# A change to a kernel

A Trainium2 kernel in Tile. Each change is traced through the code before it is run; then its result is given, and at the end why.

## The inputs

From the reference program:

~~~python
D_MODEL = 1024
BATCH = 1
SEQ = 2048
DEPTH = 1
DEC_BATCH = 8
DEC_SEQ = 1
PAST_LEN = 16384
PAGE_SIZE = 128
N_META = 16
POOL_WIDTH = D_MODEL // 2
POOL_WINDOWS = (2, 4, 8, 16)
POOL_GROUPS = len(POOL_WINDOWS)
POOL_GROUP_IN = POOL_WIDTH // POOL_GROUPS
POOL_GROUP_OUT = D_MODEL // POOL_GROUPS
POOL_HIST = max(POOL_WINDOWS) - 1
SSM_WIDTH = D_MODEL // 2
SSM_GROUP_CH = 16
SSM_GROUPS = SSM_WIDTH // SSM_GROUP_CH
SSM_STATE = 64
D_FF = 2816
CONV_W = 3
RMS_EPS = 1e-6
DT_MIN = 1e-3
DT_MAX = 1e-1
IN_COLS = POOL_WIDTH + SSM_WIDTH + 2 * D_MODEL
kernel_name = "hybrid_pool_s5_convffn_decode_step"
_first_inputs = setup_inputs
_narrow_inputs = setup_inputs
~~~

The reference program's inputs, by name, type and shape:

~~~text
x_prompt: float32 [1, 2048, 1024]
x_sample: float32 [8, 1, 1024]
state_pool: float32 [1, 8, 15, 512]
state_ssm_re: float32 [1, 8, 32, 64]
state_ssm_im: float32 [1, 8, 32, 64]
state_conv: float32 [1, 8, 2, 2816]
meta_tokens: float32 [16, 1024]
norm1_g: float32 [1, 1024]
w_in: float32 [1, 1024, 3072]
pool_w: float32 [1, 4, 128, 256]
pool_scale: float32 [1, 1024]
ssm_A_re: float32 [1, 32, 64]
ssm_A_im: float32 [1, 32, 64]
ssm_log_dt: float32 [1, 32]
ssm_B_re: float32 [1, 32, 64, 16]
ssm_B_im: float32 [1, 32, 64, 16]
ssm_C_re: float32 [1, 32, 16, 64]
ssm_C_im: float32 [1, 32, 16, 64]
ssm_D: float32 [1, 512]
w_glu: float32 [1, 512, 2048]
w_out: float32 [1, 1024, 1024]
norm2_g: float32 [1, 1024]
w_up: float32 [1, 1024, 5632]
conv_w: float32 [1, 3, 2816]
conv_b: float32 [1, 2816]
w_down: float32 [1, 2816, 1024]
norm_f_g: float32 [1024]
~~~

## The kernel

This version passes the check below. Parts that the changes do not touch are left out, as marked.

~~~python
import math
from contextlib import ExitStack
import concourse.bass as bass
import concourse.tile as tile
from concourse import mybir
from concourse.masks import make_identity
from concourse._compat import with_exitstack
F32 = mybir.dt.float32
F32R = mybir.dt.float32r
BF16 = mybir.dt.bfloat16
I32 = mybir.dt.int32
AF = mybir.ActivationFunctionType
ALU = mybir.AluOpType
MUL, ADD, SUB, MAX = ALU.mult, ALU.add, ALU.subtract, ALU.max
PSUM = bass.MemoryType.PSUM
DRAM = bass.MemoryType.DRAM
P = 128
D = 1024
KT = 8
DFF = 2816
NF = 22
NMETA = 16
NS = 8
EPS = 1e-6
G = 32
TC = 8
NCH = 258
UC = 16 + NCH
YC = 8 + NCH
MAGIC = 12582912.0
PIECES = [(0, 280), (280, 664), (664, 1048), (1048, 1432), (1432, 1816), (1816, 2072)]
PARTS = [(0, 1), (2, 3, 4, 5)]
SKIP = 14
NG = 2072 - SKIP
GP_PIECES = [(0, 266), (266, 650), (650, 1034), (1034, 1418), (1418, 1802), (1802, 2058)]
# ... lines 36 to 41 stand in the diff
    return math.ldexp(round(math.ldexp(m, n)), e - n)
INV2PI = 0.15915494309189535
C1 = _bits(INV2PI, 12)
C2 = _bits(INV2PI - C1, 12)
C3 = INV2PI - C1 - C2
LN2H = _bits(math.log(2.0), 12)
LN2L = math.log(2.0) - LN2H
@with_exitstack
def hybrid_kernel(ctx, tc, x_prompt, x_sample, state_pool, state_re, state_im, state_conv, meta,
                  norm1_g, w_in, pool_w, pool_scale, A_re, A_im, log_dt, B_re, B_im, C_re, C_im,
                  ssm_D, w_glu, w_out, norm2_g, w_up, conv_w, conv_b, w_down, norm_f_g,
                  y_p, y_s, pool_p, re_p, im_p, conv_p, pool_s, re_s, im_s, conv_s,
                  dbg=None, stop=None):
    nc = tc.nc
    V, S, T, GP = nc.vector, nc.scalar, nc.tensor, nc.gpsimd
    dma, gdma = nc.sync.dma_start, nc.gpsimd.dma_start
# ... lines 58 to 60 left out
    w_in, w_glu, w_out, w_up, w_down = w_in[0], w_glu[0], w_out[0], w_up[0], w_down[0]
    pool_w = pool_w[0]
    def pool(name, bufs=1, space=None, side=None):
        kw = dict(name=name, bufs=bufs)
        if space is not None:
            kw["space"] = space
        if side is not None:
            kw["side"] = side
        if space is not DRAM:
            kw["reuse_waits"] = "tile"
        return tc.tile_pool(**kw)
    const = ctx.enter_context(pool("const"))
    wctx = ctx.enter_context(ExitStack())
    wpool = wctx.enter_context(pool("wpool", side="right"))
    psum = ctx.enter_context(pool("psum", space=PSUM))
    dram = ctx.enter_context(pool("dram", space=DRAM))
    def bank(tag, name):
        return psum.tile([P, 512], F32, tag=tag, name=name, bufs=4)
    U1 = dram.tile([512, TC, UC], F32, name="U1")
    Y1 = dram.tile([512, TC, YC], F32, name="Y1")
    UP = dram.tile([512, 16 + 2064], F32, name="UP")
    PD = dram.tile([D, NG], F32, name="PD")
    GS = dram.tile([D, NG], F32, name="GS")
    TZ = dram.tile([G, P, P], F32, name="TZ")
# ... lines 85 to 91 stand in the diff
    colv = const.tile([P, 112], F32, name="colv")
    c_scale, c_cb, c_cw = 16, 24, 46
    warm = const.tile([P, 1], F32, name="warm")
    S.activation(warm, ident[:, 0:1], AF.Square)
    def col(i):
        return colv[:, i:i + 1]
    def split(raw, hi, lo, eng=None):
        S.copy(hi, raw)
        return (eng or V).tensor_tensor(lo, raw, hi.bitcast(F32), op=SUB)
    def load_w(srcs, name):
        raw = wpool.tile([P, 1024], F32, tag="raw", name=f"raw_{name}", bufs=2)
        hi = wpool.tile([P, 1024], F32R, tag="whi", name=f"whi_{name}", bufs=3)
        lo = wpool.tile([P, 1024], F32R, tag="wlo", name=f"wlo_{name}", bufs=3)
        n = 0
        for a, k, src in srcs:
            c = src.shape[-1]
            dst = raw[:, 0:k * (1024 // k)].rearrange("p (k c) -> p k c", k=k)[:, :, a:a + c]
            dma(dst, src)
        split(raw, hi, lo)
        return hi, lo
    def mm3(ps, wh, wl, xh, xl, start, stop):
        T.matmul(ps, wh, xh, start=start, stop=False)
        T.matmul(ps, wh, xl, start=False, stop=False)
        T.matmul(ps, wl, xh, start=False, stop=stop)
    def rest_parts(x, src, r):
        S.copy(x[:, :, 0:r], src)
        V.tensor_tensor(x[:, :, 32:32 + r], src, x[:, :, 0:r].bitcast(F32), op=SUB)
    def rest_products(ps, x, wh, wl, start, stop):
        if not stop:
            T.matmul(ps[0:64, :], x, wh, start=start, stop=False)
        T.matmul(ps[0:32, :], x[:, 0:32], wl, start=False, stop=False)
        if stop:
            T.matmul(ps[0:64, :], x, wh, start=False, stop=True)
    def rest_add(pl, x, ps, r, name):
        t = pl.tile([32, 512], F32, tag="rest", name=f"rest_{name}", bufs=1)[0:r]
        S.copy(t, ps[32:32 + r, :])
        V.tensor_tensor(x, ps[0:r, :], x, op=ADD)
        V.tensor_tensor(x, t, x, op=ADD)
    def rsqrt(pl, out, ss, n, name):
        v = pl.tile([P, 8], F32, tag="rs_v", name=f"rv_{name}", bufs=2)[:, :n]
        h = pl.tile([P, 8], F32, tag="rs_h", name=f"rh_{name}", bufs=2)[:, :n]
        t = pl.tile([P, 8], F32, tag="rs_t", name=f"rt_{name}", bufs=2)[:, :n]
        iy = pl.tile([P, 8], I32, tag="rs_i", name=f"ri_{name}", bufs=2)[:, :n]
        V.tensor_scalar(v, ss, 1.0 / D, EPS, op0=MUL, op1=ADD)
        V.tensor_scalar(h, v, -0.5, None, op0=MUL)
        V.tensor_scalar(iy, v.bitcast(I32), 1, None, op0=ALU.logical_shift_right)
# ... lines 138 to 143 left out
    def transpose_split(src, m, hi, lo, off, name):
        for q in range(2):
            ps = bank("B", f"ptr_{name}_{q}")
            v = ps.rearrange("p (k c) -> p k c", k=4)
            for k in range(4):
                kt = 4 * q + k
                T.transpose(v[:, k, 0:m], src[0:m, kt * P:(kt + 1) * P], ident[0:m, 0:m])
            dst = hi[:, 4 * q:4 * q + 4, off:off + m]
            S.copy(dst, v[:, :, 0:m])
            V.tensor_tensor(lo[:, 4 * q:4 * q + 4, off:off + m], v[:, :, 0:m], dst.bitcast(F32), op=SUB)
    gsc = ctx.enter_context(ExitStack())
    h1pool = gsc.enter_context(pool("h1pool"))
    evac = gsc.enter_context(pool("evac"))
    h0ctx = ExitStack()
    h0pool = h0ctx.enter_context(pool("h0pool"))
    hT = []
    for j, (a, b) in enumerate(PIECES):
        hp = h0pool if j in PARTS[0] else h1pool
        hT.append((hp.tile([P, KT, b - a], F32R, name=f"hTh{j}"), hp.tile([P, KT, b - a], F32R, name=f"hTl{j}")))
    usp = evac.tile([P, 4, NS], F32, name="usp")
    ssum = evac.tile([P, 4, NS], F32, name="ssum")
    psamp = evac.tile([16, 512], F32, name="psamp")
    xctx = ExitStack()
    xpool = xctx.enter_context(pool("xpool", side="right"))
    g1B = xpool.tile([P, D], F32, name="g1B")
    def norm_piece(j):
        a, b = PIECES[j]
        tiles = []
        off = 0
        if j == 0:
            tiles.append((0, 24, None))
            off = 24
        while off < b - a:
            tiles.append((off, P, a + off - 24))
            off += P
        ss = xpool.tile([P, 4], F32, tag="ss", name=f"ss_{j}", bufs=2)
        rs = xpool.tile([P, 4], F32, tag="rs", name=f"rs_{j}", bufs=2)
        xs = []
        if j == 0:
            V.memset(ss[:, 0:1], 1.0)
        for i, (o, m, p0) in enumerate(tiles):
            xt = xpool.tile([P, D], F32, tag="xt", name=f"xt_{j}_{i}", bufs=4)
            if p0 is None:
# ... lines 187 to 189 left out
            else:
                dma(xt, x_prompt[p0:p0 + P, :])
            junk = xpool.tile([P, D], BF16, tag="junk", name=f"junk_{j}_{i}", bufs=1)
            S.activation(junk[0:m], xt[0:m], AF.Square, accum_out=ss[0:m, i:i + 1])
            xs.append(xt)
        if j == 0:
            dma(g1B, norm1_g[0].partition_broadcast(P))
        rsqrt(xpool, rs[:, 0:len(tiles)], ss[:, 0:len(tiles)], len(tiles), f"n1_{j}")
        for i, (o, m, p0) in enumerate(tiles):
# ... lines 199 to 203 left out
    def proj(ps, w, j, skip=0):
        hi, lo = w
        xh, xl = hT[j]
# ... lines 207 to 212 left out
    def u_ssm(m, j, w):
# ... lines 214 to 228 left out
        else:
            nch = n // TC
            c0 = 16 + (a - 8) // TC
# ... lines 232 to 234 left out
    def u_pool(m, j, w):
# ... lines 236 to 240 left out
        rows = UP[m * P:(m + 1) * P, :]
# ... lines 242 to 262 left out
    vrow = xpool.tile([P, P], F32, tag="sr", name="vrow", bufs=2)
# ... lines 264 to 281 left out
    for r0 in range(0, 352, P):
        n = min(P, 352 - r0)
        sr = xpool.tile([P, P], F32, tag="sr", name=f"sr_{r0}", bufs=2)
# ... lines 285 to 308 left out
    def pool_d(g, j):
# ... lines 310 to 317 left out
        while step < w:
            nxt = gpool.tile([P, 400], F32, tag=f"s{step % 3}", name=f"s_{g}_{j}_{step}", bufs=1)
            lo = 2 * step - 1
# ... lines 321 to 335 left out
    def gate_pool(g, part):
        pr = gpool.tile([P, 256], F32, tag="pwr", name=f"pwr_{g}_{part}", bufs=1)
        ph = gpool.tile([P, 256], F32R, tag="pwh", name=f"pwh_{g}_{part}", bufs=2)
        pl = gpool.tile([P, 256], F32R, tag="pwl", name=f"pwl_{g}_{part}", bufs=2)
# ... lines 340 to 342 left out
        for j in PARTS[part]:
# ... lines 344 to 346 left out
            for i in range(2):
# ... lines 348 to 355 left out
                c0 = a + skip - SKIP
                nc.scalar.dma_start(PD[m * P:(m + 1) * P, c0:c0 + n], sg[:, 0:n])
                yield
    def gate_ssm(m, part):
        w = w_in_tile(16 + m, f"gs{part}_{m}")
        for j in PARTS[part]:
# ... lines 362 to 368 left out
            c0 = a + skip - SKIP
# ... lines 370 to 384 left out
    def ssm_setup():
# ... lines 386 to 395 left out
        for i, dst in enumerate((lr, li)):
# ... lines 397 to 415 left out
        dt, th, mg = t32("dt"), t32("th"), t32("mg")
        exp(dt, ld)
        V.tensor_tensor(th, li, dt, op=MUL)
        V.tensor_tensor(er, lr, dt, op=MUL)
# ... lines 420 to 422 left out
        R = tp.tile([P, G, 9], F32, name="R")
# ... lines 424 to 430 left out
        tl, A, s, ph, pl = t32("tl"), t32("A"), t32("s"), t32("ph"), t32("pl")
        V.tensor_copy(thr, th)
        tH = thr.bitcast(F32)
        V.tensor_tensor(tl, th, tH, op=SUB)
# ... lines 435 to 438 left out
        V.tensor_scalar(A, tH, C1, None, op0=MUL)
        frac(A, er)
        V.tensor_scalar(s, th, C3, None, op0=MUL)
        V.scalar_tensor_tensor(s, tl, C2, s, op0=MUL, op1=ADD)
        V.scalar_tensor_tensor(s, tH, C2, s, op0=MUL, op1=ADD)
        V.scalar_tensor_tensor(s, tl, C1, s, op0=MUL, op1=ADD)
        V.tensor_scalar(ph, A, 768.0, None, op0=ADD)
        V.tensor_scalar(ph, ph, 768.0, None, op0=SUB)
        V.tensor_tensor(A, A, ph, op=SUB)
        V.tensor_tensor(pl, A, s, op=ADD)
        ph8, pl8 = t32("ph8"), t32("pl8")
        V.tensor_scalar(ph8, ph, 8.0, None, op0=MUL)
        frac(ph8, er)
        V.tensor_scalar(pl8, pl, 8.0, None, op0=MUL)
# ... lines 453 to 489 left out
        V.tensor_tensor(den, lr, lr, op=MUL)
        V.tensor_tensor(t, li, li, op=MUL)
        V.tensor_tensor(den, den, t, op=ADD)
        V.reciprocal(den, den)
        V.tensor_scalar(nr, ar, 1.0, None, op0=SUB)
        V.tensor_tensor(qr, nr, lr, op=MUL)
        V.tensor_tensor(t, ai, li, op=MUL)
        V.tensor_tensor(qr, qr, t, op=ADD)
        V.tensor_tensor(qr, qr, den, op=MUL)
        V.tensor_tensor(qi, ai, lr, op=MUL)
        V.tensor_tensor(t, nr, li, op=MUL)
        V.tensor_tensor(qi, qi, t, op=SUB)
        V.tensor_tensor(qi, qi, den, op=MUL)
# ... lines 503 to 509 left out
        V.tensor_tensor(cr, cr, ct, op=SUB)
        V.tensor_tensor(ci, Y[:, :, 1:9], qrb, op=MUL)
        V.tensor_tensor(ct, X[:, :, 1:9], qib, op=MUL)
        V.tensor_tensor(ci, ci, ct, op=ADD)
# ... lines 514 to 523 left out
        for c in range(2):
            rows = slice(c * P, (c + 1) * P)
# ... lines 526 to 541 left out
        V.tensor_tensor(AH, AH, hs, op=ADD)
# ... lines 543 to 550 left out
        for _ in gate_ssm(m, 0):
            pass
    for g in range(4):
        for _ in gate_pool(g, 0):
# ... lines 555 to 557 left out
    BA = wk.tile([P, G, 16], F32, name="BA")
# ... lines 559 to 561 left out
    for dst, src in ((BA, B_re), (BB, B_im)):
        for i in range(2):
            dma(dst[i * 64:(i + 1) * 64], src[0].rearrange("g n p -> n g p"))
    for dst, src in ((CA, C_re), (CB, C_im)):
# ... lines 566 to 573 left out
    def wt(g, shape, tag, bufs=1):
        return wk.tile(shape, F32, tag=tag, name=f"{tag}_{g}", bufs=bufs)
# ... lines 576 to 579 left out
        GP.tensor_tensor(dst, dst, t, op=op)
# ... lines 581 to 619 left out
        V.tensor_tensor(cosT, c1, c2, op=MUL)
        V.tensor_tensor(tt, s1, s2, op=MUL)
        V.tensor_tensor(cosT, cosT, tt, op=SUB)
        tu = wt(g, [P, 17, 16], "tu")
        GP.tensor_tensor(sinT, s1, c2, op=MUL)
        GP.tensor_tensor(tu, c1, s2, op=MUL)
        GP.tensor_tensor(sinT, sinT, tu, op=ADD)
        h.update(u=u, tp=tp_, kc=kc, co=cosT.rearrange("p a b -> p (a b)")[:, 0:NCH], si=sinT.rearrange("p a b -> p (a b)")[:, 0:NCH])
    def ssm_states(g):
        h = held[g]
        u, co, si = h["u"], h.pop("co"), h.pop("si")
# ... lines 631 to 639 left out
        V.tensor_tensor(ga, pc, co, op=MUL)
        turned(gb, pc)
        V.tensor_tensor(ga, ga, gb, op=SUB)
# ... lines 643 to 653 left out
        py = bank("B", f"pyo_{g}")
# ... lines 655 to 687 left out
    for c in range(2):
        rows = slice(c * P, (c + 1) * P)
# ... lines 690 to 710 left out
    def z_piece(j):
# ... lines 712 to 715 left out
        c0 = 10 + (a + o - 10) // TC
# ... lines 717 to 736 left out
    def glu(i, w, js):
        wh, wl = w
        for j in js:
# ... lines 740 to 756 left out
            GP.tensor_tensor(m[:, 0:n], m[:, 0:n], gt[:, 0:n], op=MUL)
# ... lines 758 to 760 left out
    for i, _ in enumerate(units):
# ... lines 762 to 766 left out
    wo = octx.enter_context(pool("wo"))
    zs = zctx.enter_context(pool("zs", side="right"))
    zy = zctx.enter_context(pool("zy2", side="right"))
    wo_ = [[wo.tile([P, KT, 512], F32R, name=f"wo{n}0") for n in "hl"]]
    wo.tile([P, 64], F32, name="wo_gap")
    wo_.append([wo.tile([P, KT, 512], F32R, name=f"wo{n}1") for n in "hl"])
    def w_out_tile(i):
        raw = zs.tile([P, D], F32, tag="raw", name=f"wor_{i}", bufs=2)
        dma(raw, w_out[i * P:(i + 1) * P, :])
        for h in range(2):
            split(raw[:, 512 * h:512 * (h + 1)], wo_[h][0][:, i, :], wo_[h][1][:, i, :])
# ... lines 778 to 783 left out
    for i in range(2, KT):
        glu(i, glu_w(i), range(6))
        w_out_tile(i - 2)
    for i in range(6, KT):
# ... lines 788 to 791 left out
    upA = fctx.enter_context(pool("upA", side="right"))
    bctx = ExitStack()
    bpool = bctx.enter_context(pool("bpool", side="right"))
    nctx = ExitStack()
    ost = nctx.enter_context(pool("ost", side="right"))
    osc = nctx.enter_context(pool("osc", side="right"))
    pctx = ExitStack()
    osm = pctx.enter_context(pool("osm", side="right"))
    MGv = [t.rearrange("(k p) c -> p k c", p=P) for t in MG]
    H2v = H2.rearrange("(k p) c -> p k c", p=P)
    g2B = osc.tile([P, D], F32, name="g2B")
    begun, last_add = [], [None]
    me = osm.tile([P, KT, 64], F32R, name="me")
    V.memset(me.bitcast(F32), 0.0)
    def later(dst, src):
        with tc.issue_after(begun[0]):
            return dma(dst, src)
    def out_products(j):
        a, b = GP_PIECES[j]
        tiles = col_tiles(j)
        ss = osc.tile([P, 4], F32, tag="ss", name=f"oss_{j}", bufs=2)
        rs = osc.tile([P, 4], F32, tag="rs", name=f"ors_{j}", bufs=2)
        if j == 0:
            V.memset(ss[:, 0:1], 1.0)
        x2 = []
        for t, (o, r, p0) in enumerate(tiles):
            mt = osm.tile([P, KT, P], F32, tag="mt", name=f"mt_{j}_{t}", bufs=4)
            m = mt[:, :, 0:r]
            if p0 is None:
                begun.append(dma(m, MGv[j][:, :, o:o + r]).ins)
            else:
                later(m, MGv[j][:, :, o:o + r])
            if p0 is None:
                rest_parts(me, m, r)
            else:
                mh = osm.tile([P, KT, P], F32R, tag="mh", name=f"mh_{j}_{t}", bufs=2)
                ml = osm.tile([P, KT, P], F32R, tag="ml", name=f"ml_{j}_{t}", bufs=2)
                split(m, mh, ml)
            xt = osc.tile([P, D], F32, tag="x2", name=f"x2_{j}_{t}", bufs=4)
            if p0 is None:
                later(xt[0:8], x_sample)
                later(xt[8:10], meta[14:16, :])
            else:
                later(xt, x_prompt[p0:p0 + P, :])
            x2.append(xt)
            acc = [bank("A", f"po_{j}_{t}_{h}") for h in range(2)]
            if p0 is None:
                for h in range(2):
                    for k in range(KT):
                        rest_products(acc[h], me[:, k, :], wo_[h][0][:, k, :], wo_[h][1][:, k, :], k == 0, k == KT - 1)
                    rest_add(ost, xt[0:r, h * 512:(h + 1) * 512], acc[h], r, f"o{h}")
            else:
                for h in range(2):
                    for k in range(KT):
                        wH, wL = wo_[h][0][:, k, :], wo_[h][1][:, k, :]
                        T.matmul(acc[h], mh[:, k, :], wH, start=k == 0, stop=False)
                        T.matmul(acc[h], mh[:, k, :], wL, start=False, stop=False)
                        T.matmul(acc[h], ml[:, k, :], wH, start=False, stop=k == KT - 1)
                    c = slice(h * 512, (h + 1) * 512)
                    last_add[0] = V.tensor_tensor(xt[:, c], acc[h], xt[:, c], op=ADD)
            dma(X2D[a + o:a + o + r, :], xt[0:r])
            jk = osc.tile([P, D], BF16, tag="junk", name=f"ojk_{j}_{t}", bufs=1)
            S.activation(jk[0:r], xt[0:r], AF.Square, accum_out=ss[0:r, t:t + 1])
        return ss, rs, x2
    def out_norm(j, ss, rs, x2):
        a = GP_PIECES[j][0]
        tiles = col_tiles(j)
        if j == 0:
# ... lines 860 to 866 stand in the diff
            V.scalar_tensor_tensor(xs[0:r], x2[t][0:r], rs[0:r, t:t + 1], g2B[0:r], op0=MUL, op1=MUL)
            ht = ost.tile([P, KT, P], F32, tag="ht", name=f"ht_{j}_{t}", bufs=2)
            for q in range(2):
                ps = bank("B", f"pn2_{j}_{t}_{q}")
                v = ps.rearrange("p (k c) -> p k c", k=4)
# ... lines 872 to 880 stand in the diff
            return bpool.tile([P, 4, NH], F32, tag="B", name=f"{name}_{s}", bufs=5)
        b11, b21, b12, b22, t = bt("b11"), bt("b21"), bt("b12"), bt("b22"), bt("bt")
        for dst, k0, c in ((b11, 0, c0), (b12, 0, c0 + NH), (b22, 4, c0 + NH), (b21, 4, c0)):
            dma(dst, H2v[:, k0:k0 + 4, c:c + NH])
        ops = {}
        made = []
        def sp(key, src):
            i = SLOTS[(7 * s + len(ops)) % 8]
            x = (xe if i == 7 else xc).tile([P, 2, 4, NH], F32R, tag=f"x{i}", name=f"x{key}_{s}", bufs=1)
            split(src, x[:, 0], x[:, 1], GP if s == 0 and key in (2, 5) else V)
            ops[key] = (x[:, 0], x[:, 1])
        GP.tensor_tensor(t, b12, b11, op=SUB)
        GP.tensor_tensor(b12, b22, b12, op=SUB)
        def make(key):
            if key in ops:
                return ops[key]
            if key == 6:
                made.append(V.tensor_tensor(b11, b22, t, op=SUB))
            if key == 4:
                GP.tensor_tensor(b11, b21, b11, op=SUB)
            sp(key, {1: b11, 6: b11, 7: b12, 5: t, 3: b22, 4: b11, 2: b21}[key])
            return ops[key]
        make.made = made
        return make
    def w_ops(s, f):
        r1 = upA.tile([P, KT, P], F32, tag="r", name=f"wr1_{s}_{f}", bufs=4)
        r2 = upA.tile([P, KT, P], F32, tag="r", name=f"wr2_{s}_{f}", bufs=4)
        later(r1, w_up[:, f * P:(f + 1) * P].rearrange("(k p) c -> p k c", p=P))
        later(r2, w_up[:, DFF + f * P:DFF + (f + 1) * P].rearrange("(k p) c -> p k c", p=P))
        ops = {}
        def sp(key, src):
            hi = fw.tile([P, 4, P], F32R, tag="wh", name=f"wh{key}_{s}_{f}", bufs=9)
            lo = fw.tile([P, 4, P], F32R, tag="wl", name=f"wl{key}_{s}_{f}", bufs=9)
            split(src, hi, lo)
            ops[key] = (hi, lo)
        def st(name):
            return upA.tile([P, 4, P], F32, tag=name, name=f"w{name}_{s}_{f}", bufs=2)
        a11, a12, a21, a22 = r1[:, 0:4, :], r1[:, 4:8, :], r2[:, 0:4, :], r2[:, 4:8, :]
        s2, s3, s4 = st("S2"), st("S3"), st("S4")
        GP.tensor_tensor(s3, a11, a21, op=SUB)
        s1 = a21
        GP.tensor_tensor(s1, a21, a22, op=ADD)
        GP.tensor_tensor(s2, s1, a11, op=SUB)
        GP.tensor_tensor(s4, a12, s2, op=SUB)
        srcs = {1: a11, 6: s2, 7: s3, 5: s1, 3: s4, 4: a22, 2: a12}
        def make(key):
            if key not in ops:
                sp(key, srcs[key])
            return ops[key]
        return make
    def ft(tag, name, bufs=1):
        return fs.tile([P, NH], F32, tag=tag, name=name, bufs=bufs)
    def up(s, f, X, W):
        n = 2 * NH
        nm = f"{s}_{f}"
        pr = {}
        for key in ORDER:
            p_ = psum.tile([P, 512], F32, tag="AB"[key % 2], name=f"pu{key}_{nm}", bufs=4)
            for k in range(4):
                mm3(p_[:, 0:NH], W[key][0][:, k, :], W[key][1][:, k, :], X[key][0][:, k, :], X[key][1][:, k, :], k == 0, k == 3)
            pr[key] = p_[:, 0:NH]
        g = fs.tile([P, n + 2], F32, tag="g", name=f"g_{nm}", bufs=2)
        v = fs.tile([P, n], F32, tag="v", name=f"v_{nm}", bufs=2)
        off = 0 if s == 0 else 2
        if s:
            GP.tensor_copy(g[:, 0:2], hist[:, :, f])
        s1, s16, t, s5 = ft("s1", f"s1_{nm}"), ft("s16", f"s16_{nm}"), ft("t", f"t_{nm}"), ft("s5", f"s5_{nm}")
        S.copy(s1, pr[1])
        V.tensor_tensor(g[:, off:off + NH], pr[2], s1, op=ADD)
        V.tensor_tensor(s16, pr[6], s1, op=ADD)
        S.copy(s5, pr[5])
        V.tensor_tensor(s1, pr[5], s16, op=ADD)
        V.tensor_tensor(g[:, off + NH:off + n], pr[3], s1, op=ADD)
# ... lines 954 to 997 stand in the diff
    out_norm(4, *out_products(4))
    rest = out_products(5)
    octx.close()
    lctx = ExitStack()
    xc = lctx.enter_context(pool("xc"))
    with tc.high_priority(offset=120):
        for key in ORDER[:3]:
            mk(key)
    tc.add_manual_dep(last_add[0].ins, mk.made[0].ins.name,
                      mybir.DependencyInfo(mybir.DependencyClass.NoSync, mybir.DependencyReason.DATA),
                      reason="the next phase's first operands do not wait behind the last sum")
    pctx.close()
    fw = lctx.enter_context(pool("fw"))
    with tc.high_priority(offset=120):
        for key in ORDER[:3]:
            mw(key)
        mk(ORDER[3])
        mw(ORDER[3])
    out_norm(5, *rest)
# ... lines 1017 to 1022 stand in the diff
        X = {}
        for f in range(NF):
            if s or f:
                mw = w_ops(s, f)
            W = {}
            for key in ORDER:
                if f == 0:
                    X[key] = mk(key)
                W[key] = mw(key)
            if s == NSB - 1 and f == 0:
# ... lines 1033 to 1041 stand in the diff
        T.transpose(pq[0:88, 0:P], gsamp[:, 4 * q:4 * q + 4, :].rearrange("p b f -> p (b f)"), ident)
        so = ft("s1", f"so_{q}")
        V.tensor_copy(so[0:88, 0:P], pq[0:88, 0:P])
        for i in range(4):
            dma(conv_s[0, 4 * q + i, 1, :].rearrange("(f p) -> f p", p=P), so[i * NF:(i + 1) * NF, 0:P])
    pq = bank("B", "pgp")
    T.transpose(pq[0:44, 0:P], hist.rearrange("p k f -> p (k f)"), ident)
    so = ft("s1", "sop")
    V.tensor_copy(so[0:44, 0:P], pq[0:44, 0:P])
    dma(conv_p[0, 0].rearrange("k (f p) -> (k f) p", p=P), so[0:44, 0:P])
# ... lines 1052 to 1060 stand in the diff
        V.tensor_tensor(s0, s0, s1, op=ADD)
        rsqrt(ds_, rs[:, 0:n], s0, n, f"nf_{name}")
        for j, (x, r, dst) in enumerate(tiles):
            if scaled and j % 2:
                S.activation(x[0:r], x[0:r], AF.Copy, scale=rs[0:r, j:j + 1])
            elif scaled:
# ... lines 1067 to 1156 stand in the diff
        'norm1_g', 'w_in', 'pool_w', 'pool_scale', 'ssm_A_re', 'ssm_A_im', 'ssm_log_dt', 'ssm_B_re', 'ssm_B_im',
        'ssm_C_re', 'ssm_C_im', 'ssm_D', 'w_glu', 'w_out', 'norm2_g', 'w_up', 'conv_w', 'conv_b', 'w_down', 'norm_f_g']
_OUTS = [(1, 2048, 1024), (8, 1, 1024), (1, 1, 15, 512), (1, 1, 32, 64), (1, 1, 32, 64), (1, 1, 2, 2816),
         (1, 8, 15, 512), (1, 8, 32, 64), (1, 8, 32, 64), (1, 8, 2, 2816)]
def kernel(**inputs):
    import numpy as _np
    import concourse.bacc as _bacc
    import concourse.tile as _tile
    from concourse import mybir as _mybir
    from concourse.bass_utils import run_bass_kernel_spmd as _run
    nc = _bacc.Bacc("TRN2", target_bir_lowering=False, num_devices=1)
    arrays, args = {}, []
    for name in _INS:
        a = _np.ascontiguousarray(inputs[name])
        arrays[f"in_{name}_dram"] = a
        args.append(nc.dram_tensor(f"in_{name}_dram", a.shape, _mybir.dt.from_np(a.dtype), kind="ExternalInput").ap())
    for i, shape in enumerate(_OUTS):
        args.append(nc.dram_tensor(f"out_{i}_dram", shape, F32, kind="ExternalOutput").ap())
# ... lines 1175 to 1178 left out
~~~

## The check

Each version is built for the chip and then run in the instruction-level simulator with its race detector on. The run must end, and the outputs must be finite and agree with the reference within bounds. A version can fail by a data race, a semaphore race, a deadlock, NaN or inf, wrong values, a read of memory that it has not written, or a refusal by the build. The simulator fills memory that was never written with NaN and refuses most reads of bytes that still belong to an earlier tile. Tile gives a tile its slot at its first write; tiles of one tag take their slots in the order in which the code first writes them, while other ready work may be reordered; a deadlock over slots is found when the kernel is built.

## Change 1, to the kernel above

~~~diff
--- before.py
+++ after.py
@@ -36,6 +36,7 @@
 NH = 344
 NSB = 3
 NU = 2 * NH * NSB
+NT = 1024
 WIN = (2, 4, 8, 16)
 def _bits(x, n):
     m, e = math.frexp(x)
@@ -85,7 +86,7 @@
     MG = [dram.tile([D, b - a], F32, name=f"MG{j}") for j, (a, b) in enumerate(GP_PIECES)]
     X2D = dram.tile([NG, D], F32, name="X2D")
     H2 = dram.tile([D, NU], F32, name="H2")
-    AT = dram.tile([DFF, NU], F32, name="AT")
+    SD = [dram.tile([DFF // 2, n, NT], F32, name=f"SD{i}") for i, n in enumerate((2, 2, 3))]
     ident = const.tile([P, P], F32, name="ident")
     make_identity(nc, ident)
     stT = const.tile([P, NS, 2, NF], F32, name="stT")
@@ -860,7 +861,7 @@
             later(g2B, norm2_g[0].partition_broadcast(P))
             zpad = ost.tile([P, KT, NU - NG], F32, name="zpad")
             GP.memset(zpad, 0.0)
-            gdma(H2v[:, :, NG:NU], zpad)
+            gdma(H2v[:, :, 0:NU - NG], zpad)
         rsqrt(osc, rs[:, 0:len(tiles)], ss[:, 0:len(tiles)], len(tiles), f"n2_{j}")
         for t, (o, r, p0) in enumerate(tiles):
             xs = ost.tile([P, D], F32, tag="xs", name=f"xs_{j}_{t}", bufs=1)
@@ -872,9 +873,17 @@
                 for k in range(4):
                     T.transpose(v[:, k, 0:r], xs[0:r, (4 * q + k) * P:(4 * q + k + 1) * P], ident[0:r, 0:r])
                 S.copy(ht[:, 4 * q:4 * q + 4, 0:r], v[:, :, 0:r])
-            dma(H2v[:, :, a + o:a + o + r], ht[:, :, 0:r])
+            if p0 is None:
+                parts = ((0, NS, NH), (NS, r, 6))
+            else:
+                m = min(max(336 - p0, 0), r)
+                parts = ((0, m, p0 + 8), (m, r, p0 + m + 16))
+            for i0, i1, c in parts:
+                if i1 > i0:
+                    dma(H2v[:, :, c:c + i1 - i0], ht[:, :, i0:i1])
     hist = upA.tile([P, 2, NF], F32, name="hist")
     gsamp = upA.tile([P, NS, NF], F32, name="gsamp")
+    asamp = upA.tile([P, NF, NS], F32, name="asamp")
     def b_tiles(s):
         c0 = 2 * NH * s
         def bt(name):
@@ -954,44 +963,83 @@
         V.tensor_tensor(t, pr[7], s16, op=ADD)
         GP.tensor_tensor(v[:, NH:n], t, s5, op=ADD)
         V.tensor_tensor(v[:, 0:NH], pr[4], t, op=ADD)
-        if s < NSB - 1:
-            GP.tensor_copy(hist[:, :, f], g[:, off + n - 2:off + n])
+        GP.tensor_copy(hist[:, :, f], g[:, off + n - 2:off + n])
+        c = fs.tile([P, n], F32, tag="c", name=f"c_{nm}", bufs=2)
+        if s == 0:
+            S.copy(gsamp[:, :, f], g[:, NH:NH + 8])
+            GP.tensor_copy(g[:, NH + 6:NH + 8], g[:, NH - 2:NH])
+            def at(i):
+                return bass.AP(tensor=g.tensor, offset=g.offset + 6 + i, ap=[list(g.ap[0]), [NH, 2], [1, NH - 8]])
+            cv = c.rearrange("p (h c) -> p h c", h=2)[:, :, 8:]
         else:
-            GP.tensor_copy(hist[:, :, f], g[:, off + n - 8:off + n - 6])
-        o = 10 if s == 0 else 0
-        m = n - o
-        h0 = 8 if s == 0 else 0
-        c = fs.tile([P, n], F32, tag="c", name=f"c_{nm}", bufs=2)
-        S.activation(c[:, o:n], g[:, h0:h0 + m], AF.Identity, scale=col(c_cw + f), bias=col(c_cb + f))
-        V.scalar_tensor_tensor(c[:, o:n], g[:, h0 + 1:h0 + 1 + m], col(c_cw + NF + f), c[:, o:n], op0=MUL, op1=ADD)
-        V.scalar_tensor_tensor(c[:, o:n], g[:, h0 + 2:h0 + 2 + m], col(c_cw + 2 * NF + f), c[:, o:n], op0=MUL, op1=ADD)
+            def at(i):
+                return g[:, i:i + n]
+            cv = c
+        S.activation(cv, at(0), AF.Identity, scale=col(c_cw + f), bias=col(c_cb + f))
+        V.scalar_tensor_tensor(cv, at(1), col(c_cw + NF + f), cv, op0=MUL, op1=ADD)
+        V.scalar_tensor_tensor(cv, at(2), col(c_cw + 2 * NF + f), cv, op0=MUL, op1=ADD)
         if s == 0:
-            V.tensor_copy(gsamp[:, :, f], g[:, 0:8])
-            V.tensor_scalar(c[:, 0:8], stT[:, :, 0, f], col(c_cw + f), col(c_cb + f), op0=MUL, op1=ADD)
-            V.scalar_tensor_tensor(c[:, 0:8], stT[:, :, 1, f], col(c_cw + NF + f), c[:, 0:8], op0=MUL, op1=ADD)
-            V.scalar_tensor_tensor(c[:, 0:8], g[:, 0:8], col(c_cw + 2 * NF + f), c[:, 0:8], op0=MUL, op1=ADD)
-            V.memset(c[:, 8:10], 0.0)
+            cs = c[:, NH:NH + 8]
+            V.tensor_scalar(cs, stT[:, :, 0, f], col(c_cw + f), col(c_cb + f), op0=MUL, op1=ADD)
+            V.scalar_tensor_tensor(cs, stT[:, :, 1, f], col(c_cw + NF + f), cs, op0=MUL, op1=ADD)
+            V.scalar_tensor_tensor(cs, gsamp[:, :, f], col(c_cw + 2 * NF + f), cs, op0=MUL, op1=ADD)
+            V.memset(c[:, 0:8], 0.0)
         S.activation(c, c, AF.Gelu_apprx_tanh)
         GP.tensor_tensor(c, c, v, op=MUL)
-        GP.dma_start(AT[f * P:(f + 1) * P, 2 * NH * s:2 * NH * (s + 1)], c)
+        if s == 0:
+            GP.tensor_copy(asamp[:, f, :], c[:, NH:NH + 8])
+        inner.append(c)
+        if f % 2 == 0:
+            return
+        ce, co = inner
+        inner.clear()
+        o = 8 if s == 0 else 0
+        w = NH - o
+        q0 = s * NH - 8 if s else 0
+        rows = slice(f // 2 * P, (f // 2 + 1) * P)
+        def put(i, x):
+            GP.dma_start(SD[i][rows, :, q0:q0 + w], x[:, :, o:])
+        ce, co = [x.rearrange("p (h c) -> p h c", h=2) for x in (ce, co)]
+        e = fe.tile([P, 3, NH], F32, tag="e", name=f"e_{nm}", bufs=1)
+        put(1, co)
+        V.tensor_tensor(e[:, 0], ce[:, 1], co[:, 1], op=ADD)
+        V.tensor_tensor(e[:, 1], e[:, 0], ce[:, 0], op=SUB)
+        V.tensor_tensor(ce[:, 1], ce[:, 0], ce[:, 1], op=SUB)
+        V.tensor_tensor(e[:, 2], co[:, 0], e[:, 1], op=SUB)
+        put(0, ce)
+        put(2, e)
+    inner = []
     ORDER = (1, 2, 6, 5, 3, 7, 4)
     SLOTS = (0, 1, 2, 6, 3, 4, 5, 7)
     def sname(pl, tag, name):
         return pl.tile([P, 4, P], F32, tag=tag, name=name, bufs=2).rearrange("p a b -> p (a b)").bitcast(F32R)
-    def dw_tile(f, h, name):
-        raw = upA.tile([P, KT, P], F32, tag="r", name=f"dwr_{name}", bufs=4).rearrange("p (k a) b -> p k (a b)", k=2)
-        hi = dpre.tile([P, 2, 512], F32R, tag="hi", name=f"dwh_{name}", bufs=3)
-        lo = dpre.tile([P, 2, 512], F32R, tag="lo", name=f"dwl_{name}", bufs=3)
-        ins = dma(raw, w_down[f * P:(f + 2) * P, h * 512:(h + 1) * 512].rearrange("(k p) c -> p k c", p=P))
-        split(raw, hi, lo)
+    DPROD = {1: ((0, 0), ((0, 0),)), 2: ((1, 0), ((1, 0),)), 6: ((2, 1), ((1, 1), (0, 1), (0, 0))), 5: ((2, 0), ((0, 1), (0, 0))),
+             3: ((2, 2), ((1, 1),)), 7: ((0, 1), ((1, 1), (0, 1))), 4: ((1, 1), ((1, 1), (0, 1), (0, 0), (1, 0)))}
+    SIGNS = {6: (SUB, ADD), 5: (SUB,), 7: (SUB,), 4: (SUB, ADD, SUB)}
+    def t_tile(key, kp, hi, lo, pl=None):
+        raws = []
+        for n, (kr, h) in enumerate(DPROD[key][1]):
+            raw = (pl or dt).tile([P, 4, P] if pl else [P, 512], F32, tag="S3" if pl else "tr", name=f"tr_{key}_{kp}_{n}", bufs=2 if pl else 6)
+            if pl:
+                raw = raw.rearrange("p a b -> p (a b)")
+            f = 2 * kp + kr
+            dma(raw, w_down[f * P:(f + 1) * P, h * 512:(h + 1) * 512])
+            raws.append(raw)
+        for n, op in enumerate(SIGNS.get(key, ())):
+            GP.tensor_tensor(raws[0], raws[0], raws[n + 1], op=op)
+        split(raws[0], hi, lo)
+        return hi, lo
+    def s_tile(key, h, k0):
+        i, part = DPROD[key][0]
+        nm = f"{key}_{h}_{k0}"
+        m = min(2, NF // 2 - k0)
+        raw = upA.tile([P, KT, P], F32, tag="r", name=f"sr_{nm}", bufs=4).rearrange("p (k a) b -> p k (a b)", k=2)[:, 0:m]
+        hi = dpre.tile([P, 2, 512], F32R, tag="hi", name=f"sh_{nm}", bufs=3)[:, 0:m]
+        lo = dpre.tile([P, 2, 512], F32R, tag="lo", name=f"sl_{nm}", bufs=3)[:, 0:m]
+        ins = dma(raw, SD[i][k0 * P:(k0 + m) * P, part, h * 512:(h + 1) * 512].rearrange("(k p) c -> p k c", p=P)).ins
+        for k in range(m):
+            split(raw[:, k], hi[:, k], lo[:, k])
         return hi, lo, ins
-    def a_tiles(b, f, dst):
-        c0 = 10 + 512 * b
-        raw = upA.tile([P, KT, P], F32, tag="r", name=f"ar_{b}_{f}", bufs=4).rearrange("p (k a) b -> p k (a b)", k=2)
-        dma(raw, AT[f * P:(f + 2) * P, c0:c0 + 512].rearrange("(k p) c -> p k c", p=P))
-        for k in range(2):
-            split(raw[:, k, :], *dst[k])
-        return dst
     for j in range(4):
         out_norm(j, *out_products(j))
     mk, mw = b_tiles(0), w_ops(0, 0)
@@ -1017,6 +1065,7 @@
     nctx.close()
     fs = lctx.enter_context(pool("fs"))
     xe = lctx.enter_context(pool("xe"))
+    fe = lctx.enter_context(pool("fe"))
     for s in range(NSB):
         if s:
             mk = b_tiles(s)
@@ -1033,9 +1082,9 @@
                 bctx.close()
                 dpre = fctx.enter_context(pool("dpre", side="right"))
             if s == NSB - 1 and f == NF - 1:
-                w_first = dw_tile(0, 0, "0_0_0")
-                first = (sname(upA, "S2", "ah_0_0"), sname(upA, "S3", "al_0_0")), (sname(upA, "S4", "ah_0_1"), dpre.tile([P, 512], F32R, name="al_0_1"))
-                a_first = a_tiles(0, 0, first)
+                s_first = s_tile(1, 0, 0)
+                t_first = [t_tile(1, 0, sname(upA, "S2", "th_0"), sname(upA, "S4", "tl_0"), upA),
+                           t_tile(1, 1, sname(upA, "S2", "th_1"), sname(upA, "S4", "tl_1"), upA)]
             up(s, f, X, W)
     for q in range(2):
         pq = bank("B", f"pgs_{q}")
@@ -1052,9 +1101,32 @@
     lctx.close()
     dctx = ExitStack()
     ds_ = dctx.enter_context(pool("ds"))
-    da = dctx.enter_context(pool("da"))
+    dt = dctx.enter_context(pool("dt"))
     gfB = ds_.tile([P, D], F32, name="gfB")
-    dma(gfB, norm_f_g.partition_broadcast(P))
+    x1 = [ds_.tile([P, D], F32, name=f"x1_{q}") for q in range(8)]
+    x2 = [ds_.tile([P, D], F32, name=f"x2_{q}") for q in range(8)]
+    L, R = slice(0, 512), slice(512, D)
+    ss = [[[ds_.tile([P, 5], F32, name=f"dss_{r}_{h}_{c}") for c in range(2)] for h in range(2)] for r in range(2)]
+    for r in range(2):
+        for h in range(2):
+            for c in range(2):
+                V.memset(ss[r][h][c], 1.0)
+    def token_parts(r, q):
+        out = []
+        starts = (0, 336, 680, NT)
+        first = ((0, 672, 1360), (336, 1016, 1704))[r]
+        for s in range(NSB):
+            a, b = max(q * P, starts[s]), min((q + 1) * P, starts[s + 1])
+            if a < b:
+                out.append((a - q * P, b - q * P, first[s] + a - starts[s]))
+        return out
+    def residual(dst, r, q, c):
+        for a, b, p in token_parts(r, q):
+            dma(dst[a:b], X2D[10 + p:10 + p + b - a, c])
+    def half_sum(x, s):
+        jk = ds_.tile([P, 512], BF16, tag="junk", name="djk", bufs=1)
+        r = x.shape[0]
+        S.activation(jk[0:r], x, AF.Square, accum_out=s)
     def last_norm(tiles, s0, s1, name, scaled=False):
         n = len(tiles)
         rs = ds_.tile([P, 5], F32, tag="rs", name=f"drs_{name}", bufs=2)
@@ -1067,90 +1139,129 @@
                 V.tensor_scalar(x[0:r], x[0:r], rs[0:r, j:j + 1], None, op0=MUL)
             else:
                 V.scalar_tensor_tensor(x[0:r], x[0:r], rs[0:r, j:j + 1], gfB[0:r], op0=MUL, op1=MUL)
-            dma(dst, x[0:r])
-    def down(b, rest):
-        extra = None
-        c0 = 10 + 512 * b
-        last = b == 3
-        x2, x2_rows = [], []
-        at = []
-        for j in range(4):
-            x2.append(ds_.tile([P, D], F32, tag="x2", name=f"dx2_{b}_{j}", bufs=6))
-            x2_rows.append((X2D[c0 + P * j:c0 + P * (j + 1), :]))
-        tiles = [(x2[j], P, y_p[0, 512 * b + P * j:512 * b + P * (j + 1), :]) for j in range(4)]
-        if b == 1:
-            xe, se = rest
-            tiles.append((xe, NS, y_s.rearrange("b o d -> (b o) d")))
-        ss = [ds_.tile([P, 5], F32, tag=f"ss{h}", name=f"dss_{b}_{h}", bufs=2) for h in range(2)]
-        def half_sum(j, h, r):
-            jk = ds_.tile([P, 512], BF16, tag="junk", name=f"djk_{b}_{j}_{h}", bufs=1)
-            S.activation(jk[0:r], tiles[j][0][0:r, 512 * h:512 * (h + 1)], AF.Square, accum_out=ss[h][0:r, j:j + 1])
-        def add(j, h, acc):
-            c = slice(h * 512, (h + 1) * 512)
-            V.tensor_tensor(x2[j][:, c], acc, x2[j][:, c], op=ADD)
-            half_sum(j, h, P)
-        def products(acc, j, i, w, k2):
-            xh, xl = at[i][0][:, j * P:(j + 1) * P], at[i][1][:, j * P:(j + 1) * P]
-            T.matmul(acc, xh, w[0][:, k2, :], start=i == 0, stop=False)
-            T.matmul(acc, xh, w[1][:, k2, :], start=False, stop=False)
-            T.matmul(acc, xl, w[0][:, k2, :], start=False, stop=i == NF - 1)
+            for a, b, d in dst:
+                dma(d, x[a:b])
+    def outputs(r, q):
+        return [(a, b, y_p[0, p:p + b - a, :]) for a, b, p in token_parts(r, q)]
+    xs = ds_.tile([NS, D], F32, name="xsamp")
+    se = ds_.tile([P, NF, 64], F32R, name="se")
+    def samples_add(ae, cols, name):
+        t = ds_.tile([32, 512], F32, tag="rest", name=f"rest_{name}", bufs=1)[0:NS]
+        S.copy(t, ae[32:32 + NS, :])
+        V.tensor_tensor(t, ae[0:NS, :], t, op=ADD)
+        for c in cols:
+            V.tensor_tensor(xs[:, c], t, xs[:, c], op=ADD)
+    SAMPLES = {1: (0, (L, R)), 2: (1, (L,)), 5: (0, (R,)), 3: (1, (R,))}
+    DORDER = (1, 2, 6, 5, 3, 7, 4)
+    NP = NF // 2
+    tops = {}
+    def t_make(key, kp):
+        if (key, kp) not in tops:
+            tops[key, kp] = t_tile(key, kp, *[dt.tile([P, 512], F32R, tag=f"t{n}", name=f"t{n}_{key}_{kp}", bufs=13) for n in "hl"])
+    def finish(key, h, j, acc):
+        q = 4 * h + j
+        a, b = x1[q], x2[q]
+        if key == 1:
+            S.copy(b[:, L], acc)
+            V.tensor_tensor(a[:, L], acc, a[:, L], op=ADD)
+        elif key == 2:
+            V.tensor_tensor(a[:, L], acc, a[:, L], op=ADD)
+            half_sum(a[:, L], ss[0][h][0][:, j:j + 1])
+        elif key == 6:
+            V.tensor_tensor(b[:, L], acc, b[:, L], op=ADD)
+            GP.tensor_tensor(a[:, R], a[:, R], b[:, L], op=ADD)
+        elif key == 5:
+            V.tensor_tensor(a[:, R], acc, a[:, R], op=ADD)
+            V.tensor_tensor(b[:, R], acc, b[:, R], op=ADD)
+        elif key == 3:
+            V.tensor_tensor(a[:, R], acc, a[:, R], op=ADD)
+            half_sum(a[:, R], ss[0][h][1][:, j:j + 1])
+        elif key == 7:
+            V.tensor_tensor(b[:, L], acc, b[:, L], op=ADD)
+            GP.tensor_tensor(b[:, R], b[:, R], b[:, L], op=ADD)
+            half_sum(b[:, R], ss[1][h][1][:, j:j + 1])
+            xr = ds_.tile([P, 512], F32, tag="xr", name=f"xr_{q}", bufs=2)
+            residual(xr, 1, q, L)
+            GP.tensor_tensor(b[:, L], b[:, L], xr, op=ADD)
+            if h == 1:
+                GP.tensor_tensor(b[:, R], b[:, R], gfB[:, R], op=MUL)
+        else:
+            V.tensor_tensor(b[:, L], b[:, L], acc, op=SUB)
+            half_sum(b[:, L], ss[1][h][0][:, j:j + 1])
+            if h == 1:
+                GP.tensor_tensor(b[:, L], b[:, L], gfB[:, L], op=MUL)
+    for k in range(2):
+        tops[1, k] = t_first[k]
+    for n, key in enumerate(DORDER):
         for h in range(2):
-            V.memset(ss[h], 1.0)
-            acc = [bank("AB"[h], f"pd_{b}_{h}_{j}") for j in range(4)]
-            ws = []
-            for f in range(0, NF, 2):
-                begun = (b, h, f) == (0, 0, 0)
-                w = w_first if begun else dw_tile(f, h, f"{b}_{h}_{f}")
-                if begun:
-                    at += a_first
-                elif h == 0:
-                    at += a_tiles(b, f, [[da.tile([P, 512], F32R, tag=f"a{n}", name=f"a{n}_{b}_{f + k}", bufs=24) for n in "hl"] for k in range(2)])
-                if last and h == 1 and f >= NF - 4:
-                    ws.append((f, w))
-                    continue
-                for k2 in range(2):
-                    for j in range(4):
-                        products(acc[j], j, f + k2, w, k2)
-                if h == 0 and f == 8:
-                    with tc.issue_after(w[2].ins):
+            acc = [bank("AB"[h], f"pd_{key}_{h}_{j}") for j in range(4)]
+            last = (key, h) == (DORDER[-1], 1)
+            ae = bank("B", f"pde_{key}") if h == 0 and key in SAMPLES else None
+            ops = []
+            for k0 in range(0, NP, 2):
+                ks = range(k0, min(k0 + 2, NP))
+                if h == 0:
+                    for k in ks:
+                        t_make(key, k)
+                elif n + 1 < len(DORDER) and k0 % 4 == 0:
+                    t_make(DORDER[n + 1], k0 // 2)
+                    t_make(DORDER[n + 1], k0 // 2 + 1)
+                sh, sl, ins = s_first if (key, h, k0) == (1, 0, 0) else s_tile(key, h, k0)
+                for k in ks:
+                    ops.append((k, sh[:, k - k0], sl[:, k - k0]))
+                def products(j, k, xh, xl):
+                    c = slice(j * P, (j + 1) * P)
+                    th, tl = tops[key, k]
+                    T.matmul(acc[j], xh[:, c], th, start=k == 0, stop=False)
+                    T.matmul(acc[j], xh[:, c], tl, start=False, stop=False)
+                    T.matmul(acc[j], xl[:, c], th, start=False, stop=k == NP - 1)
+                if not (last and k0 >= NP - 3):
+                    for o in ops:
                         for j in range(4):
-                            dma(x2[j], x2_rows[j])
-                if b == 0 and h == 1 and f == 8:
-                    xe = ds_.tile([NS, D], F32, name="xe")
-                    sr = ds_.tile([P, NF, NS], F32, name="sraw")
-                    se = ds_.tile([P, NF, 64], F32R, name="se")
-                    with tc.issue_after(w[2].ins):
-                        dma(xe, X2D[0:NS, :])
-                        dma(sr, AT[:, 0:NS].rearrange("(f p) c -> p f c", p=P))
-                    V.memset(se.bitcast(F32), 0.0)
-                    rest_parts(se, sr, NS)
-                    extra = (xe, se)
-                if b == 1:
-                    if f == 0:
-                        ae = bank("BA"[h], f"pde_{h}")
-                    for k2 in range(2):
-                        rest_products(ae, se[:, f + k2, :], w[0][:, k2, :], w[1][:, k2, :], f + k2 == 0, f + k2 == NF - 1)
+                            products(j, *o)
+                    if ae is not None:
+                        if key != 1:
+                            rests = [o[0] for o in ops]
+                        else:
+                            rests = (range(0, 4), range(4, 8), range(8, NP))[k0 // 2 - 3] if k0 > 4 else ()
+                        for k in rests:
+                            rest_products(ae, se[:, 2 * k + SAMPLES[key][0], :], *tops[key, k], k == 0, k == NP - 1)
+                    ops = []
+                if (key, h) == (1, 0):
+                    if k0 == 0:
+                        V.memset(se.bitcast(F32), 0.0)
+                        rest_parts(se, asamp, NS)
+                    with tc.issue_after(ins):
+                        if k0 in (4, 6):
+                            for q in range(2 * k0 - 8, 2 * k0 - 4):
+                                residual(x1[q], 0, q, slice(0, D))
+                        if k0 == 6:
+                            dma(xs, X2D[0:NS, :])
+                        if k0 == 8:
+                            dma(gfB, norm_f_g.partition_broadcast(P))
+                if (key, h) == (2, 0) and k0 in (4, 6, 8, 10):
+                    with tc.issue_after(ins):
+                        for q in range(k0 - 4, k0 - 2):
+                            residual(x2[q][:, R], 1, q, R)
             for j in range(4):
-                for f, w in ws:
-                    for k2 in range(2):
-                        products(acc[j], j, f + k2, w, k2)
-                add(j, h, acc[j])
-                if last:
-                    c = slice(h * 512, (h + 1) * 512)
-                    GP.tensor_tensor(x2[j][:, c], x2[j][:, c], gfB[:, c], op=MUL)
-            if last and h == 1:
-                for j in (0, 2):
-                    last_norm(tiles[j:j + 2], ss[0][:, j:j + 2], ss[1][:, j:j + 2], f"{b}_{j}", scaled=True)
-            if b == 1:
-                rest_add(ds_, xe[:, h * 512:(h + 1) * 512], ae, NS, f"d{h}")
-                half_sum(4, h, NS)
-        if not last:
-            n = len(tiles)
-            last_norm(tiles, ss[0][:, 0:n], ss[1][:, 0:n], f"{b}")
-        return extra
-    rest = None
-    for b in range(4):
-        rest = down(b, rest)
+                for o in ops:
+                    products(j, *o)
+                finish(key, h, j, acc[j])
+            if ae is not None:
+                samples_add(ae, SAMPLES[key][1], f"{key}")
+            if key == 3:
+                tiles = [(x1[4 * h + j], P, outputs(0, 4 * h + j)) for j in range(4)]
+                if h == 0:
+                    for c, cols in enumerate((L, R)):
+                        half_sum(xs[:, cols], ss[0][0][c][0:NS, 4:5])
+                    tiles.append((xs, NS, [(0, NS, y_s.rearrange("b o d -> (b o) d"))]))
+                m = len(tiles)
+                last_norm(tiles, ss[0][h][0][:, 0:m], ss[0][h][1][:, 0:m], f"0_{h}")
+            if key == 4:
+                tiles = [(x2[4 * h + j], P, outputs(1, 4 * h + j)) for j in range(4)]
+                for j in range(0, 4, 4 - 2 * h):
+                    e = slice(j, j + 4 - 2 * h)
+                    last_norm(tiles[e], ss[1][h][0][:, e], ss[1][h][1][:, e], f"1_{h}_{j}", scaled=h == 1)
     dctx.close()
     fctx.close()
 _INS = ['x_prompt', 'x_sample', 'state_pool', 'state_ssm_re', 'state_ssm_im', 'state_conv', 'meta_tokens',
~~~

### Trace

1. Hunks in order.
- `NT = 1024` is added. `AT` becomes three DRAM tiles `SD` of [1408, 2|2|3, 1024].
- The zero pad of `H2` moves from columns 2058:2064 to 0:6, and `out_norm` writes `H2` in split column ranges.
- `asamp` [P,22,8] joins `upA`.
- `up` gets a new `hist` range, a hand-built access pattern over `g`, sample columns at 344:352, and pair writes through `inner`, `e` and `put`.
- `t_tile` and `s_tile` replace `dw_tile` and `a_tiles`. Pool `fe` is new, and the prefetch uses tags S2, S3, S4, r.
- The down phase is rewritten with seven products. Pool `dt` replaces `da`, and `ds` holds `x1`, `x2`, `xs`, `se`, `xr`.

2. Are all 2064 columns of `H2` written? The rest tile (r=10) gives samples 0..7 → 344..351 and meta 8..9 → 6..7. For p0=0, m=128, so columns start at 8. For p0=256, m=80: rows 0:80 → 264..343 and rows 80:128 → 352..399. For p0=384, m=0, so columns start at 400. Prompt 2047 goes to 2063. With 0:6 zero, every column is written exactly once.

3. `up` at s=0: does the convolution see the right neighbours? `g` holds pad 0..5, meta 6..7, prompts 0..335 at 8..343, samples at 344..351, prompts 336..671 at 352..687. `gsamp` takes 344:352 first, then `g[:, 350:352]` receives 342:344 (prompts 334, 335). `at(i)` starts at 6+i and steps 344 for two runs of 336. Run 0 reads from 6+i and run 1 from 350+i, so column 352 sees 350, 351, 352. The largest index is 8+344+335=687, below 690, so unwritten 688..689 stays unread. The partition step is `g.ap[0]`, and with the largest index at 687 no later dim leaves the row.

4. Is all of `c` written before Gelu? `cv` covers 8:344 and 352:688, `cs` covers 344:352, and the memset covers 0:8. `hist` takes the last two columns, 686:688 for s=0 and 688:690 for s=2 (prompts 2046, 2047). s=1 reads `hist` into `g[:,0:2]` earlier in the same call than it rewrites it.

5. `inner` holds an even and an odd `c`, and the tag has bufs=2. For f=0 `up` returns; for f=1 both are consumed. The third `c` waits only on the first pair's DMAs, which were traced before it. NF=22 leaves nothing over between segments.

6. Token columns: s=0 writes 336 at q0=0, s=1 writes 344 at 336, s=2 writes 344 at 680, ending at 1024. `token_parts` for half 0 uses prompts 0, 672, 1360. `H2` column 688 is prompt 672 and 1376 is 1360. For half 1, 1032−16=1016 and 1720−16=1704, whose last is 2047. Residual rows `10 + p` match `X2D`.

7. Algebra. With A11=ce0, A12=co0, A21=ce1, A22=co1: e0=A21+A22, e1=e0−A11, the rewritten ce1=A11−A21, e2=A12−e1. `ce[:, 1]` is overwritten only after e0 read it. Weights: key 6 is B22−B12+B11, key 5 is B12−B11, key 7 is B22−B12, key 4 is B22−B12+B11−B21.
The `DPROD` parts pair e1, e0, ce1, A22 with those. `finish` gives x1 L=P1+P2 and x1 R=P1+P6+P5+P3. It gives x2 R=P5+P1+P6+P7 and x2 L=P1+P6+P7−P4 plus the residual in `xr`. All four are the Winograd sums.

8. Samples: key 1 adds even·B11 to L and R, and key 5 adds even·(B12−B11) to R, leaving even·B12. Key 2 adds odd·B21 to L and key 3 adds odd·B22 to R. The key 1 `rests` run at k0=6, 8, 10 over 0..3, 4..7, 8..10, so start and stop each fire once. `asamp` is copied after the multiply by `v`, before the pair rewrite.

9. Can tags th/tl (13 buffers) block? A usual key holds 11. At h=1, k0=0 two more fill 13. At k0=4 two are requested after products of k 0..3 were traced, and at k0=8 two more after k 0..7. Each wait points backwards. For `tr`, key 4 needs 4 of 6.
The prefetch uses S2 twice, S4 twice and S3 twice after all seven `mw` calls of f=21, so the older users' last reads are already traced.

10. PSUM: `acc` takes four A or four B banks. `ae` takes a B slot at h=0 and `samples_add` ends it before h=1 needs its fourth B bank, so no cycle. For (4, h=1), k0=8 and 10 are delayed; `ops` keeps k=8, 9, 10 and the stop falls at k=10. Two of three `hi` slots are held there.
GpSimd operands in `finish` are all SBUF; each Vector op has one PSUM input.

11. Space in bytes, limit about 208 KiB. Printed const is about 2400.
- Loop: xc 77056, xe 11008, fw 36864, fs 22080, fe 4128, upA 30272, bpool 27520; total with const 211328.
- Before `nctx.close()`: xc 77056, fw 36864, upA 30272, bpool 27520, ost 14528, osc 22912; with const 211552.
- Down: ds 87104, dt 65536, upA 30272, dpre 24576; with const 209888.
All fit, the tightest by about 1,300. Left-out lines might hold further const tiles; this is the remaining doubt.

12. Are late reads backed by writes? `x1` residuals are issued at key 1, k0=4 and 6, before its `finish`. `x2` R comes at key 2, k0=4..10, ahead of key 5. `gfB` comes at key 1. The `ss` tiles are memset to 1.0, which covers rows 8.. of column 4. The early `s_first` reads SD[0] rows 0:256, tokens 0:512, written in s=0 and s=1. The name `djk` repeats, and `x1_0` also names an operand tile in `xc`; no printed line makes names unique keys across pools.

13. Weighing: no certain fault was found. The riskiest new access is `at(i)` over `g`, closed by `GP.tensor_copy(g[:, NH + 6:NH + 8], g[:, NH - 2:NH])` and the bound of 687. What could still fail is space in the builder's own count, or a builder check on the hand-built pattern or on names. The forecast is a pass.

Verdict before the run: it passes the check (chance of passing: 82 in 100).

### Result

The version passed the check.

## Why change 1 passed

A near version read memory that it had not written, or went out of bounds:

~~~text
RuntimeError: Attempt to read data for sbuf tensor se_22280 (id: 3473) accessed memory that's potentially conflicting with
  - x1_2_18724 (line 898, id: 2850)
~~~

From that version to this one:

~~~diff
--- before.py
+++ after.py
@@ -1220,7 +1220,11 @@
                         for j in range(4):
                             products(j, *o)
-                        if ae is not None:
-                            f = 2 * o[0] + SAMPLES[key][0]
-                            rest_products(ae, se[:, f, :], *tops[key, o[0]], o[0] == 0, o[0] == NP - 1)
+                    if ae is not None:
+                        if key != 1:
+                            rests = [o[0] for o in ops]
+                        else:
+                            rests = (range(0, 4), range(4, 8), range(8, NP))[k0 // 2 - 3] if k0 > 4 else ()
+                        for k in rests:
+                            rest_products(ae, se[:, 2 * k + SAMPLES[key][0], :], *tops[key, k], k == 0, k == NP - 1)
                     ops = []
                 if (key, h) == (1, 0):
~~~

The easiest place to break was `se`, the samples' operand. Its writes, `V.memset(se.bitcast(F32), 0.0)` and `rest_parts(se, asamp, NS)`, stand under `if k0 == 0:` in `(key, h) == (1, 0)`, below that trip's products. Any sample product traced on that trip would precede them.

The near version called `rest_products(ae, se[:, f, :], ...)` for every `o`, key 1 and `k0 == 0` included. Its first read of `se` was thus traced before any write, and nothing could make it wait for a later write. The message names exactly this: a read of `se_22280` meets bytes of `x1_2_18724`. That is likely the up phase's operand for key 1, s=2, in `xc`.

Here `(range(0, 4), range(4, 8), range(8, NP))[k0 // 2 - 3] if k0 > 4 else ()` gives key 1 no sample product at k0=0, 2, 4, then 0..3, 4..7 and 8..10 at k0=6, 8, 10. All 11 run once, after the writes, with start at k=0 and stop at k=10. Keys 2, 5 and 3 come later. The rule, that traced order decides what a read depends on, comes from the code and the message.

The trace in hindsight. The forecast was right, but the deciding order was never traced. Step 8 counted the key 1 trips correctly ("The key 1 `rests` run at k0=6, 8, 10 over 0..3, 4..7, 8..10") and used them only for start and stop. Step 12 asked whether late reads are backed by writes and left out `se`; step 13 named `at(i)` as riskiest.

Step 5 is false in "waits only on the first pair's DMAs": the slot of `ce` is also read by the Vector sums, such as `V.tensor_tensor(e[:, 1], e[:, 0], ce[:, 0], op=SUB)`.

The byte totals of step 11 recount as stated. The pass settles its doubt over left-out const tiles, and the doubts over the hand-built pattern and the repeated names, for build and simulator. The chip was not run.

To carry over. When a loop reads a tile that is first written inside one of its own trips, find the earliest read in traced order, helper calls included, and check that it stands after that write.
